# Two modulated layers with spatial gating, gated convolutions and branched attention

A Trainium2 kernel in raw Bass, and a series of changes to it. Each change is traced through the code, then its result is given.

The kernel streams fp32 weight pieces through four `raw` slots; ACT writes a high part to `w_hi`, DVE writes the remainder to `w_lo`, and four split slots feed the tensor engine. Each phase is a list of chunks whose token string sets the order of weight halves (`s`), modulation pieces (`m`) and evacuation steps (`E`) on the engines. For a phase in `H_OF`, DVE and ACT build 16 normalized and modulated tiles in `h_op`, each with a high and a low half, and the tensor engine accumulates a chunk into PSUM banks. Results of one chunk are evacuated while the next chunk is split, and chunks of kind `dn` are added into the resident `x`. Ordering between engines is by explicit semaphores, and most of their targets come from counts that are computed when the program is built.

## The inputs

The reference program's inputs, by name, type and shape:

~~~text
x: float32 [1, 256, 2048]
c: float32 [1, 2048]
mod_w: float32 [2, 2048, 12288]
mod_b: float32 [2, 12288]
norm_gain: float32 [2, 2, 2048]
ffn_w_up: float32 [2, 2048, 11264]
ffn_conv_w: float32 [2, 3, 11264]
ffn_conv_b: float32 [2, 11264]
ffn_w_down: float32 [2, 5632, 2048]
sgu_w_in: float32 [1, 2048, 8192]
sgu_v_gain: float32 [1, 4096]
sgu_w_s: float32 [1, 16, 128, 128]
sgu_b_s: float32 [1, 16, 128]
sgu_w_out: float32 [1, 4096, 2048]
kv_gain: float32 [2048]
kv_mod_w: float32 [2048, 4096]
kv_mod_b: float32 [4096]
w_kv: float32 [2048, 3072]
cmp_pos: float32 [2, 32, 128]
cmp_w1: float32 [2, 4096, 128]
cmp_w2: float32 [2, 128, 128]
k_gain: float32 [3, 128]
nsa_w_in: float32 [1, 2048, 2096]
nsa_q_gain: float32 [1, 128]
nsa_w_o: float32 [1, 2048, 2048]
~~~

## The kernel

This version passes the check below. Parts that the changes do not touch are left out, as marked.

~~~python
from contextlib import ExitStack
import numpy as np
import concourse.bass as bass
from concourse import mybir
P = 128
D = 2048
T = 256
KT = D // P
EPS = 1e-6
SGU_W = 2 * D
SGU_G = 16
D_FF = 11 * D // 4
FT = D_FF // P
NH, NKV, HD = 16, 4, 128
GRP = NH // NKV
CMP_LEN, CMP_STRIDE = 32, 16
NCMP = T // CMP_STRIDE - 1
NB = NKV * NCMP
NGATE = 3 * NH
BIG = 1e30
COLS = 512
TPC = COLS // P
KPP = 4
PIECE = KPP * COLS
SUB = PIECE // 2
RAW_SLOTS = 4
SPLIT_SLOTS = 4
HILO = 2 * T
F32, F32R = mybir.dt.float32, mybir.dt.float32r
ALU, ACT, AX = mybir.AluOpType, mybir.ActivationFunctionType, mybir.AxisListType
MODS = [("mod0", 0), ("mod0", 1), ("mod0", 2), ("mod0", 3), ("mod0", 4), ("mod0", 5), ("kv", 0), ("kv", 1),
        ("mod1", 0), ("mod1", 1), ("mod1", 2), ("mod1", 3), ("mod1", 4), ("mod1", 5)]
SH1_0, SC1_0, G1_0, SH2_0, SC2_0, G2_0, SH_KV, SC_KV, SH1_1, SC1_1, G1_1, SH2_1, SC2_1, G2_1 = range(14)
GAIN_OF = {SC1_0: 0, SC2_0: 1, SC_KV: 4, SC1_1: 2, SC2_1: 3}
C_MODB = 0
C_GAIN = C_MODB + len(MODS) * KT
C_VGAIN = C_GAIN + 5 * KT
C_CONVW = C_VGAIN + SGU_W // P
C_CONVB = C_CONVW + 2 * 3 * 2 * FT
C_KG = C_CONVB + 2 * 2 * FT
C_QG = C_KG + 3
C_POS = C_QG + 1
C_W2 = C_POS + 2 * CMP_LEN
N_SMALL = C_W2 + 2 * HD
DW = 16 + T
N_POS = 2 * DW + 2
PAT = {
    "P0": "sssEsEsEsssE",
    "P2": "sssEsEsEsmssEm",
    "P3": "sssEsEsEsmmssEm",
    "D0": "sssEsEsEsEss",
    "D3": "sssEsEsEsmmEssm",
    "F2": "sssEsEsEsEssmm",
    "F3": "sssEsEsEsEssmmm",
    "Q0": "sssEEsEsEs",
    "Q1": "sssEEsEsEsm",
    "H0": "mmmmmmmmE" + 4 * "ssm",
    "H": 4 * "ssm",
    "HE": "E" + 4 * "ssm",
    "G1": "smmE",
}
HALF_SETS = [(0, 0, "H0"), (1, 0, "H"), (1, 1, "HE"), (0, 1, "H"), (0, 2, "HE"), (1, 2, "H"), (1, 3, "HE"),
             (0, 3, "H")]
RUN_ENDS = [0, 2, 4, 6, 7]
RUN_STARTS = [0, 1, 3, 5, 7]
EVACUATE_V, FINISH_V = {}, {}
for run, hs in enumerate(RUN_ENDS):
    for i in range(4):
        for table_, at in ((EVACUATE_V, 8 * hs + 2 * i + 4), (FINISH_V, 8 * hs + 2 * i + 5)):
            key = ("head", at // 8, at % 8) if at < 64 else ("sgu_u0", 0, at - 64)
            table_.setdefault(key, []).append((run, hs, i))
QUARTERS = 4
READY_QUARTER = 3
def ready_after(k):
    return QUARTERS * READY_QUARTER + sum(2 if j in GAIN_OF else 1 for j in range(2, k + 1))
def mod_place(m):
    if m < 2 * KT:
        quarter, r = divmod(m, 2 * KT // QUARTERS)
        return r // TPC, TPC * quarter + r % TPC
    return divmod(m, KT)
class Chunk:
    def __init__(self, kind, loc, pattern, source):
        self.kind, self.loc, self.pattern, self.source = kind, loc, pattern, source
        self.tokens = PAT[pattern]
        self.nsub = self.tokens.count("s")
        self.n = {}
def is_looped(name, chunks):
    return len(chunks) >= 6 and name not in ("kv", "head")
def plan():
    phases = []
    def add(name, kinds, count, pattern, source):
        phases.append((name, [Chunk(kinds[i % len(kinds)], i // len(kinds), pattern, source)
                              for i in range(count)]))
# ... lines 94 to 123 left out
    for name, chunks in phases:
        for ch in chunks:
            ch.in_looped = is_looped(name, chunks)
            ch.n = dict(count)
            ch.piece_of, ch.kinds_of = [], []
            halves = 0
            for tok in ch.tokens:
                if tok == "m" or (tok == "s" and halves % 2 == 0):
                    ch.kinds_of.append("m" if tok == "m" else "w")
                halves += tok == "s"
                if tok != "E":
                    ch.piece_of.append(len(ch.kinds_of) - 1)
                else:
                    ch.piece_of.append(None)
            count["G"] += len(ch.kinds_of)
            pieces = [i for i, k in enumerate(ch.kinds_of) if k == "m"]
            if pieces and ch.in_looped:
                count["moved"] += 1
            for i, off in enumerate(pieces):
                if (count["M"] + i + 1) % KT == 0:
# ... lines 144 to 170 left out
def free_rule(ch):
    if ch.kind in ("v", "kvt"):
        return "vread", ch.n["vread"] + 1
    if ch.kind == "dn":
        return "xlow", TPC * (ch.n["xup"] + 1)
    return "zsum", ch.n["zsum"] + 1
class At:
    def __init__(self, first, second=None, it=None, back=0):
        self.first, self.second, self.it, self.back = first, second, it, back
    def val(self, f):
        a = f(self.first)
        if self.second is None:
            return a
        step = f(self.second) - a
        return a - step * self.back + self.it * step if step else a
    def static(self, f):
        assert self.second is None or f(self.first) == f(self.second)
        return f(self.first)
# ... lines 189 to 204 left out
PHASES, EVERY, TOTAL, MOD_END = plan()
BY_NAME = dict(PHASES)
ORDER = {ch.n["c"]: ch for ch in EVERY}
def build(nc, io, stop=None):
# ... lines 209 to 215 left out
    with ctx:
        def sb(name, shape, dt=F32):
            return ctx.enter_context(nc.sbuf_tensor(name, shape, dt))
        with nc.sbuf_tensor("attn_area", [P, KT * HILO], F32) as attn_area:
            pass
        h_op = sb("h_op", [P, KT, HILO], F32R)
        with nc.sbuf_tensor("mix_area", [P, KT * HILO], F32) as mix_area:
# ... lines 223 to 245 left out
        banks = ctx.enter_context(nc.psum_tensor("banks", [P, 8, 512], F32))
# ... lines 247 to 262 left out
        def sem(name):
            return ctx.enter_context(nc.semaphore(name))
# ... lines 265 to 355 left out
        def vec(slice_, kt):
            return modv[:, slice_, kt:kt + 1] if isinstance(kt, int) else modv[:, slice_, bass.ds(kt, 1)]
        def col(c0, i):
            return small[:, c0 + i:c0 + i + 1] if isinstance(i, int) else small[:, bass.ds(i + c0, 1)]
        H_OF = {"head": (SH1_0, SC1_0, True), "up00": (SH2_0, SC2_0, True), "kv": (SH_KV, SC_KV, True),
                "q": (SH1_1, SC1_1, False), "up10": (SH2_1, SC2_1, True)}
        H_ORDER = [n for n, _ in PHASES if n in H_OF]
        STAT_ORDER = [n for n in H_ORDER if H_OF[n][2]]
        FINISHED = {"sgu_o0": [G1_0], "sgu_o1": [SH2_0], "up00": [SC2_0], "dn00": [G2_0],
                    "up01": [SH_KV], "up02": [SC_KV], "kv": [SH1_1, SC1_1], "wo": [G1_1, SH2_1], "up10": [SC2_1],
                    "dn10": [G2_1]}
        GATE_OF = {"sgu_o0": G1_0, "sgu_o1": G1_0, "dn00": G2_0, "dn01": G2_0, "dn02": G2_0, "wo": G1_1,
                   "dn10": G2_1, "dn11": G2_1, "dn12": G2_1}
        PHASE_OF = {}
# ... lines 370 to 372 left out
        X_FROM = {"up00": "sgu_o1", "kv": "dn02", "up10": "wo"}
        def h_index(name):
            return H_ORDER.index(name)
# ... lines 376 to 388 left out
        def stages_at(name, cur, first, e):
            if cur.first.kind == "vh":
                return ()
            if first and (name in H_OF or name == "wo"):
                return range(4) if e == 0 else ()
            return range(4) if cur.first.kind == "gate" else (e,)
        def done_wait(eng, prev):
            eng.wait_ge(sub_done, prev.val(lambda c: c.n["S"] + c.nsub))
        UPDATES = {0: [(0, j) for j in range(TPC)], 1: [(1, j) for j in range(TPC)],
                   "all": [(0, 0), (0, 1), (1, 0), (0, 2), (1, 1), (0, 3), (1, 2), (1, 3)]}
        def h_tiles(e):
            return {0: range(0, 8), 1: range(8, 12), 2: range(12, 16), 3: range(0)}[e]
        def group(prev):
            return 4 * (prev.static(lambda c: c.n["c"] % 2))
        UNITS = [(h, qb) for h in range(NH) for qb in range(2)]
# ... lines 404 to 415 left out
        def scores(i):
            return area[:, 528 * (i % 4):528 * (i % 4) + 528]
        def both(ap, n):
            return ap.rearrange("p (b k) -> p b k", b=2)[:, :, 0:n]
        def probs_t(i):
            o = 2112 + 640 * (i % 2)
            return area[:, o:o + 640]
# ... lines 423 to 472 left out
        def attention_dve(dve):
# ... lines 474 to 506 left out
            for i in range(len(UNITS) + 4):
# ... lines 508 to 543 left out
                if 0 <= j < len(UNITS):
# ... lines 545 to 548 left out
                    dve.tensor_tensor(f, f, gates[:, qb, :].rearrange("p (b h) -> p h b", h=NH)[:, h, :],
                                      ALU.mult).then_inc(coef_ready, 1)
        def attention_pool(pool):
            for j in range(len(UNITS)):
                keys = P * (UNITS[j][1] + 1)
                pool.wait_ge(coef_ready, j + 1)
                for b, (o, n) in enumerate(((0, NCMP), (16, keys), (16 + T, keys))):
                    part = scores(j)[:, o:o + n]
                    last = pool.tensor_scalar(part, part, coef[:, 3 * j + b:3 * j + b + 1], None, ALU.mult)
                last.then_inc(weights_scaled, 1)
        def attention_pe(pe):
# ... lines 560 to 575 left out
            pe.matmul(banks[:, 5, 0:NB], ones[:, :], sq_c, start=True, stop=True).then_inc(square_sums, 1)
            pe.wait_ge(zsum, BY_NAME["q1"][-1].n["zsum"] + 1)
            for h in range(NH):
                if h % TPC == 0:
# ... lines 580 to 583 left out
            pe.wait_ge(rms_inverted, 2)
            pe.wait_ge(zsum, BY_NAME["gate"][0].n["zsum"] + 1)
            for r in range(2 * NKV):
                last = pe.matmul(banks[:, 4 + r // 2, T * (r % 2):T * (r % 2 + 1)],
# ... lines 588 to 602 left out
            def score(i):
                h, qb = UNITS[i]
                g, keys = h // GRP, P * (qb + 1)
                if i >= 2:
                    pe.wait_ge(scores_scaled, i - 1)
                query = q_raw[:, T * h + P * qb:T * h + P * (qb + 1)]
                pe.matmul(banks[:, i % 2, 0:keys], query, k_slc[:, T * g:T * g + keys], start=True, stop=True,
                          skip_group_check=True)
                pe.matmul(banks[:, i % 2, T:T + keys], query, k_win[:, T * g:T * g + keys], start=True,
                          stop=True, skip_group_check=True)
                pe.matmul(banks[:, 2 + i % 2, 0:NCMP], query, kcmp[:, NCMP * g:NCMP * (g + 1)], start=True,
                          stop=True, skip_group_check=True).then_inc(qk_done, 1)
            score(0)
            for i in range(len(UNITS) + 4):
# ... lines 617 to 633 left out
                if i >= 4:
# ... lines 635 to 646 left out
                    pe.matmul(out, vcmp[0:NCMP, HD * g:HD * (g + 1)], pt[0:NCMP, 512:640], start=False, stop=True,
                              skip_group_check=True).then_inc(pv_done, 1)
        def z_view(prev):
            kind = prev.first.kind
            if kind in ("ua", "uv"):
                return zpad[:, :, 2:T + 2]
            if kind == "u":
                return y4
            if kind == "q":
                o = TPC * T * prev.first.loc
                return q_raw[:, o:o + TPC * T].rearrange("p (j t) -> p j t", j=TPC)
            dst = {0: kc0, 1: vc0, 2: k_slc, 4: k_win}[prev.first.loc]
            return dst.rearrange("p (j t) -> p j t", j=4)
        def local(prev):
            phase = BY_NAME[PHASE_OF[id(prev.first)]]
            c0 = 0 if prev.first.kind == "v" else phase[0].n["c"]
            per = 2 if prev.first.kind in ("ua", "uv") else 1
            return prev.val(lambda c: (c.n["c"] - c0) // per)
        def act_tiles(prev):
            k = local(prev)
            return act_op[:, TPC * k:TPC * k + TPC, :] if isinstance(k, int) else \
                act_op[:, bass.ds(k * TPC, TPC), :]
        def v_bank(i, n):
            return banks[:, 2 * i + n, :].rearrange("p (c t) -> p c t", t=P)
        def v_tiles(k, n):
            return sv[:, 4 * k:4 * k + 4, P * n:P * (n + 1)]
        def conv_col(prev, tap, j):
            name = PHASE_OF[id(prev.first)]
            layer, part = int(name[2]), int(name[3])
            k = local(prev)
            base = (C_CONVB + layer * 2 * FT) if tap is None else C_CONVW + (layer * 3 + tap) * 2 * FT
            base += (FT if prev.first.kind == "uv" else 0) + 16 * part + j
            return small[:, base + 4 * k:base + 4 * k + 1] if isinstance(k, int) else \
                small[:, bass.ds(k * 4 + base, 1)]
        def blk_view(i):
            return blk_op[:, i * CMP_LEN * 2 * NB:(i + 1) * CMP_LEN * 2 * NB].rearrange(
                "p (l n) -> p l n", l=CMP_LEN)
        def mix_weights(dve):
# ... lines 685 to 695 left out
            for n in range(2):
                dve.tensor_scalar(w_sn[:, n, :, :], w_sT, vstat[:, 22 + n:23 + n], None, ALU.mult).then_inc(wsn, 1)
        def mix_tiles(dve, g):
            dve.wait_ge(mix_loaded, 32)
            for ct in range(SGU_W // P):
                dve.wait_ge(mixed, ct + 1)
                dve.scalar_tensor_tensor(
                    out=sv[:, ct, :].rearrange("p (n t) -> p n t", n=2),
                    in0=banks[:, g + ct % 4, 0:T].rearrange("p (n t) -> p n t", n=2), scalar=col(C_VGAIN, ct),
                    in1=b_sb[:, ct // 2, :].rearrange("p (o t) -> p o t", o=1).to_broadcast([P, 2, P]),
                    op0=ALU.mult, op1=ALU.add).then_inc(sv_ready, 1)
        block = ctx.enter_context(nc.Block())
        @block.sync
        def _(sp):
            def first_pieces(slots):
                for s in slots:
                    sp.dma_start(raw[:, s, :], io["stream"][s * P:(s + 1) * P, :]).then_inc(raw_loaded[s], 16)
            sp.dma_start(c_all[0:1, :], io["c"]).then_inc(c_loaded, 16)
            first_pieces((0, 1))
            sp.dma_start(x[:, :, :], io["x"].rearrange("p (k t) -> p k t", t=T)).then_inc(x_loaded, 16)
            first_pieces((2, 3))
            sp.dma_start(small[:, :], io["small"]).then_inc(small_loaded, 16)
            full = n_pieces // RAW_SLOTS
            with sp.Fori(1, full) as i:
                for s in range(RAW_SLOTS):
                    sp.wait_ge(stream, i * (2 * RAW_SLOTS) + (2 * (s + 1) - 2 * RAW_SLOTS))
                    sp.dma_start(raw[:, s, :], io["stream"][bass.ds(i * (RAW_SLOTS * P) + s * P, P), :]) \
                        .then_inc(raw_loaded[s], 16)
            for g in range(full * RAW_SLOTS, n_pieces):
                sp.wait_ge(stream, 2 * (g - RAW_SLOTS + 1))
                sp.dma_start(raw[:, g % RAW_SLOTS, :], io["stream"][g * P:(g + 1) * P, :]) \
                    .then_inc(raw_loaded[g % RAW_SLOTS], 16)
            last = phases[-1][1]
            if last[0].kind == "dn" and len(last) == 4:
                for i, ch in enumerate(last):
                    sp.wait_ge(xlow, TPC * (ch.n["xup"] + 1))
                    sp.dma_start(io["out"].rearrange("p (k t) -> p k t", t=T)[:, TPC * i:TPC * (i + 1), :],
                                 x[:, TPC * i:TPC * (i + 1), :]).then_inc(stored, 16)
                sp.wait_ge(stored, 64)
        @block.scalar
        def _(act):
# ... lines 737 to 747 left out
            act.activation(rstd[:, :], banks[:, 0, 0:T], ACT.Sqrt, scale=1.0 / D, bias=eps[:, :]) \
                .then_inc(rms_ok, 1)
            def split_hi(cur, u, tok):
                off, chunk = cur.first.piece_of[tok], cur.first
                slot = cur.static(lambda c: (c.n["G"] + off) % RAW_SLOTS)
                out = cur.static(lambda c: (c.n["S"] + u) % SPLIT_SLOTS)
                act.wait_ge(raw_loaded[slot], cur.val(lambda c: 16 * ((c.n["G"] + off) // RAW_SLOTS + 1)))
                if cur.second is not None or chunk.n["S"] + u >= SPLIT_SLOTS:
                    act.wait_ge(sub_done, cur.val(lambda c: c.n["S"] + u - SPLIT_SLOTS + 1))
                n = KT * NGATE if chunk.kind == "gate" else SUB
                half = (u % 2) * SUB
                act.activation(w_hi[:, out, 0:n], raw[:, slot, half:half + n], ACT.Copy).then_inc(hi_ready, 1)
            def evacuate_v(run, hs, i):
                k = 4 * BY_NAME["head"][hs].half + i
                if run < 2:
                    act.wait_ge(sub_done, 8 * hs + 2 * i + 2)
                    for n in range(2):
                        last = act.activation(v_tiles(k, n), v_bank(i, n), ACT.Copy)
                    last.then_inc(v_copied, 1)
                if run >= 3:
                    act.wait_ge(v_added, 4 * (run - 2) + i + 1)
                    for n in range(2):
                        last = act.activation(v_tiles(k, n), v_tiles(k, n), ACT.Gelu_apprx_tanh)
                    last.then_inc(vread, 1)
            def square_v(run, hs, i):
                if run < 3:
                    return
                k = 4 * BY_NAME["head"][hs].half + i
                done = 4 * (run - 3) + i
                act.wait_ge(h_ready, KT)
                act.wait_ge(vread, done + 1)
                for n in range(2):
                    if done:
                        act.wait_ge(vsq, 2 * done + n - 1)
                    act.activation(temp[:, n, 0:COLS].rearrange("p (c t) -> p c t", t=P), v_tiles(k, n),
                                   ACT.Square, accum_out=vstat[:, k + 8 * n:k + 8 * n + 1]).then_inc(vsq, 1)
            def make_h(name, tiles, fresh, ready):
                i = h_index(name)
                if fresh and name != "head":
                    k = STAT_ORDER.index(name)
                    act.wait_ge(xhalf, 3 * k)
                    for j in range(TPC):
                        act.wait_ge(xlow, TPC * BY_NAME[X_FROM[name]][3].n["xup"] + j + 1)
                        act.activation(y4[:, j, :], x[:, 3 * TPC + j, :], ACT.Square).then_inc(squared, 1)
                    act.wait_ge(summed, k + 1)
# ... lines 793 to 795 left out
                shift = H_OF[name][0]
                act.wait_ge(mod_ready, ready)
                for kt in tiles:
                    act.wait_ge(normed, KT * i + kt + 1)
                    act.activation(h_op[:, kt, 0:T], temp8[:, kt % 8, :], ACT.Identity, bias=vec(shift, kt)) \
                        .then_inc(h_hi, 1)
            def evacuate(e, name, cur, prev, first):
                kind = prev.first.kind
                g = group(prev)
                if e == 0 and kind in ("ua", "uv", "u", "kvf", "q", "cmp", "gate"):
                    done_wait(act, prev)
                    if kind == "cmp":
                        out, src = cmp_g[:, :].rearrange("p (i n) -> p i n", i=2), banks[:, g:g + 2, NB:2 * NB]
# ... lines 809 to 848 left out
                if e == 0 and kind == "kvt":
                    done_wait(act, prev)
                    dst = v_slc if prev.first.loc == 3 else v_win
                    act.activation(dst.rearrange("p (n c) -> p n c", n=2), banks[:, g:g + 2, :], ACT.Copy) \
# ... lines 853 to 863 left out
            def step(name, cur, prev, first):
                u, e = 0, 0
                if name == "head" and cur.first.hs == 5:
                    act.dma_start(w_sT, io["w_s"].rearrange("p (g t) -> p g t", g=SGU_G)).then_inc(mix_loaded, 16)
                    act.dma_start(b_sb, io["b_s"].rearrange("p (g t) -> p g t", g=SGU_G)).then_inc(mix_loaded, 16)
                for tok, t in enumerate(cur.first.tokens):
                    if t == "s":
                        split_hi(cur, u, tok)
                        if name in ("head", "sgu_u0"):
                            hs = cur.first.hs if name == "head" else cur.first.loc
                            for what in FINISH_V.get((name, hs, u), []):
                                square_v(*what)
                            for what in EVACUATE_V.get((name, hs, u), []):
                                evacuate_v(*what)
                        u += 1
                    elif t == "E":
                        if name == "head":
                            quarter = cur.first.loc
                            make_h(name, range(TPC * quarter, TPC * (quarter + 1)), first,
                                   READY_QUARTER * (quarter + 1))
                        for stage in stages_at(name, cur, first, e):
                            evacuate(stage, name, cur, prev, first)
                        if first and name in H_OF and name != "head":
# ... lines 887 to 890 left out
        def _(dve):
# ... lines 892 to 896 left out
            dve.memset(ones[:, :], 1.0).then_inc(consts_set, 1)
            def split_lo(cur, u, tok):
                off, chunk = cur.first.piece_of[tok], cur.first
                slot = cur.static(lambda c: (c.n["G"] + off) % RAW_SLOTS)
                out = cur.static(lambda c: (c.n["S"] + u) % SPLIT_SLOTS)
                dve.wait_ge(hi_ready, cur.val(lambda c: c.n["S"] + u + 1))
                n = KT * NGATE if chunk.kind == "gate" else SUB
                half = (u % 2) * SUB
                dve.tensor_tensor(w_lo[:, out, 0:n], raw[:, slot, half:half + n], w_hi[:, out, 0:n].bitcast(F32),
                                  ALU.subtract).then_inc(stream, 2 if chunk.kind == "gate" else 1)
            def mod_piece(cur, m, tok):
                off = cur.first.piece_of[tok]
                slot = cur.static(lambda c: (c.n["G"] + off) % RAW_SLOTS)
                dve.wait_ge(raw_loaded[slot], cur.val(lambda c: 16 * ((c.n["G"] + off) // RAW_SLOTS + 1)))
                looped = cur.first.in_looped
                slice_, kt = mod_place(cur.first.n["M"] + m)
                column = KT * slice_ + kt
                out = mod_col[:, m:m + 1] if looped else mod_sums[:, column:column + 1]
                if looped and m == 0:
                    dve.wait_ge(mod_moved, cur.val(lambda c: c.n["moved"]))
                dve.wait_ge(c_ready, 1)
                dve.tensor_tensor_reduce(raw[:, slot, :], raw[:, slot, :], c_all[:, :], 1.0, 0.0, ALU.mult, ALU.add,
                                         out).then_inc(stream, 2)
                of_chunk = cur.first.kinds_of.count("m")
                if m == of_chunk - 1:
                    if looped:
                        dve.wait_ge(stream, cur.val(lambda c: 2 * (c.n["G"] + off + 1)))
                        first_column = cur.val(lambda c: c.n["M"])
                        dst = mod_sums[:, first_column:first_column + of_chunk] if isinstance(first_column, int) \
                            else mod_sums[:, bass.ds(first_column, of_chunk)]
                        dve.tensor_copy(dst, mod_col[:, 0:of_chunk]).then_inc(mod_moved, 1)
            def add_v(run, hs, i):
                if run < 2:
                    return
                half = BY_NAME["head"][hs].half
                dve.wait_ge(sub_done, 8 * hs + 2 * i + 2)
                if run == 4:
                    dve.wait_ge(v_added, i + 1)
                else:
                    dve.wait_ge(v_copied, 4 * half + i + 1)
                for n in range(2):
                    part = v_tiles(4 * half + i, n)
                    last = dve.tensor_tensor(part, v_bank(i, n), part, ALU.add)
                last.then_inc(v_added, 1)
            def mod_vector(k, quarter=None):
                if quarter is None:
                    dve.wait_ge(stream, 2 * (MOD_END[k]["piece"] + 1))
# ... lines 944 to 946 left out
                else:
                    dve.wait_ge(stream, 2 * (BY_NAME["head"][2 * quarter].n["G"] + (0 if quarter else 2 * TPC)))
                    lo, n, ready = TPC * quarter, TPC, READY_QUARTER * (quarter + 1)
                out = modv[:, k, lo:lo + n]
                dve.tensor_tensor(out, out, small[:, C_MODB + KT * k + lo:C_MODB + KT * k + lo + n], ALU.add) \
                    .then_inc(mod_ready, 1)
                if k in GAIN_OF:
                    g = C_GAIN + KT * GAIN_OF[k] + lo
                    dve.wait_ge(mod_ready, ready - 1)
                    dve.scalar_tensor_tensor(out=out, in0=out, scalar=1.0, in1=small[:, g:g + n], op0=ALU.add,
                                             op1=ALU.mult).then_inc(mod_ready, 1)
            def invert_rms(k):
                dve.wait_ge(rms_ok, k + 1)
                dve.reciprocal(rstd[:, :], rstd[:, :]).then_inc(rstd_ok, 1)
            def make_h(name, tiles, fresh, ready):
                i = h_index(name)
                shift, scale, _ = H_OF[name]
                if fresh:
# ... lines 965 to 967 left out
                    dve.wait_ge(rstd_ok, k + 1)
                dve.wait_ge(mod_ready, ready)
                if name == "q":
                    dve.wait_ge(blk_lo, 2)
                def norm(kt):
                    if kt >= 8:
                        dve.wait_ge(h_ready, KT * i + kt - 7)
                    elif i:
                        dve.wait_ge(h_ready, KT * i)
                    dve.scalar_tensor_tensor(out=temp8[:, kt % 8, :], in0=x[:, kt, :], scalar=vec(scale, kt),
                                             in1=rstd[:, :], op0=ALU.mult, op1=ALU.mult).then_inc(normed, 1)
                def low(kt):
                    dve.wait_ge(h_hi, KT * i + kt + 1)
                    dve.scalar_tensor_tensor(out=h_op[:, kt, T:HILO], in0=temp8[:, kt % 8, :],
                                             scalar=vec(shift, kt), in1=h_op[:, kt, 0:T].bitcast(F32),
                                             op0=ALU.add, op1=ALU.subtract).then_inc(h_ready, 1)
                for kt in list(tiles)[:2]:
                    norm(kt)
                for kt in tiles:
                    if kt + 2 <= tiles[-1]:
                        norm(kt + 2)
                    low(kt)
            def evacuate(e, name, cur, prev, first):
                kind = prev.first.kind
                g = group(prev)
                if e == 0 and name == "sgu_u0" and cur.first.loc == 1:
                    mix_tiles(dve, group(cur))
                if e == 0 and kind in ("ua", "uv", "u", "kvf", "q", "cmp", "gate"):
                    dve.wait_ge(zlo, prev.val(lambda c: c.n["zlo"] + 1))
                    if kind == "cmp":
                        out, src = cmp_g[:, :].rearrange("p (i n) -> p i n", i=2), banks[:, g:g + 2, 0:NB]
                    elif kind == "gate":
                        out, src = gates_t, banks[0:NGATE, g, 0:T]
                    else:
                        out, src = z_view(prev), banks[:, g:g + 4, 0:T]
                    dve.tensor_tensor(out, src, out, ALU.add).then_inc(zsum, 1)
                if e == 1 and kind in ("ua", "uv"):
                    dve.wait_ge(zeroed, 1)
                    for j in range(TPC):
                        dve.wait_ge(tap2, prev.val(lambda c: TPC * c.n["tap2"]) + j + 1)
                        dve.scalar_tensor_tensor(
                            out=y4[:, j, :], in0=zpad[:, j, 1:1 + T], scalar=conv_col(prev, 1, j),
                            in1=y4[:, j, :], op0=ALU.mult, op1=ALU.add).then_inc(tap1, 1)
                    for j in range(TPC):
                        dve.wait_ge(tap1, prev.val(lambda c: TPC * c.n["tap1"]) + j + 1)
                        last = dve.scalar_tensor_tensor(
                            out=y4[:, j, :], in0=zpad[:, j, 0:T], scalar=conv_col(prev, 0, j),
                            in1=y4[:, j, :], op0=ALU.mult, op1=ALU.add)
                    last.then_inc(conv, 1)
                whole = first and name in H_OF
                if kind == "dn" and (e == 0 or e == 1 and not whole):
                    gate, n = GATE_OF[PHASE_OF[id(prev.first)]], prev.first.n["xup"]
                    if e == 0:
                        dve.wait_ge(mod_ready, ready_after(gate))
                        if n:
                            dve.wait_ge(xlow, TPC * n)
                    for part, j in UPDATES["all" if whole else e]:
                        if part:
                            dve.wait_ge(xup, TPC * n + j + 1)
                        elif j < TPC - 1:
                            dve.wait_ge(tile_done, (TPC - 1) * n + j + 1)
                        else:
                            done_wait(dve, prev)
                        kt = TPC * prev.first.loc + j
                        dve.scalar_tensor_tensor(
                            out=x[:, kt, :], in0=banks[:, g + j, T * part:T * (part + 1)], scalar=vec(gate, kt),
                            in1=x[:, kt, :], op0=ALU.mult, op1=ALU.add).then_inc(xlow if part else xup, 1)
                if kind == "uv" and first and e == 2:
                    dve.wait_ge(conv, prev.val(lambda c: c.n["conv"] + 1))
                    dve.wait_ge(gated, prev.val(lambda c: c.n["gated"]))
                    dve.tensor_tensor(y, y, gt, ALU.mult).then_inc(prod, 1)
                if kind == "uv" and first and e == 3:
                    dve.wait_ge(ahi, prev.val(lambda c: c.n["ahi"] + 1))
                    rows = act_tiles(prev)
                    dve.tensor_tensor(rows[:, :, T:HILO], y4, rows[:, :, 0:T].bitcast(F32), ALU.subtract) \
                        .then_inc(alo, 1)
                if e == 3 and first and name == "sgu_u0":
                    mix_weights(dve)
                if e == 3 and first and name == "wo":
                    attention_dve(dve)
            def step(name, cur, prev, first):
                u = m = e = 0
                for tok, t in enumerate(cur.first.tokens):
                    if t == "s":
                        split_lo(cur, u, tok)
                        if name in ("head", "sgu_u0"):
                            hs = cur.first.hs if name == "head" else cur.first.loc
                            for what in EVACUATE_V.get((name, hs, u), []):
                                add_v(*what)
                        u += 1
                    elif t == "m":
                        mod_piece(cur, m, tok)
                        m += 1
                        if name == "head" and first and m == 6:
                            invert_rms(0)
                    else:
                        if first and e == 0:
                            for k in FINISHED.get(name, []):
                                mod_vector(k)
                        if name == "head":
# ... lines 1068 to 1085 left out
        def _(pool):
# ... lines 1087 to 1090 left out
            def sum_squares(k, q):
# ... lines 1092 to 1094 left out
                name = STAT_ORDER[k]
                pool.wait_ge(xlow, TPC * (BY_NAME[X_FROM[name]][q].n["xup"] + 1))
                tiles = x[:, TPC * q:TPC * (q + 1), :].rearrange("p k t -> p (k t)")
                if n:
                    pool.wait_ge(xhalf, n)
                pool.tensor_tensor(y, tiles, tiles, ALU.mult).then_inc(xsq, 1)
                pool.wait_ge(xsq, n + 1)
                if n:
                    pool.wait_ge(xsum, n)
                pool.tensor_tensor(gt[:, 512:1024], y[:, 0:512], y[:, 512:1024], ALU.add).then_inc(xhalf, 1)
                pool.wait_ge(xhalf, n + 1)
                pool.tensor_tensor(gt[:, 256:512], gt[:, 512:768], gt[:, 768:1024], ALU.add).then_inc(xquarter, 1)
                pool.wait_ge(xquarter, n + 1)
                if q == 0:
                    pool.tensor_copy(gt[:, 0:256], gt[:, 256:512]).then_inc(xsum, 1)
                else:
                    pool.tensor_tensor(gt[:, 0:256], gt[:, 0:256], gt[:, 256:512], ALU.add).then_inc(xsum, 1)
            pool.wait_ge(mix_loaded, 32)
            pool.affine_select(out=w_sT, in_=w_sT, compare_op=ALU.is_ge, fill=0.0, base=0,
                               pattern=[[0, SGU_G], [1, P]], channel_multiplier=-1).then_inc(masked, 1)
            def step(name, cur, prev, first):
                kind = prev.first.kind if prev else None
                if kind == "u" or kind == "uv" and not first:
                    if kind == "uv":
                        pool.wait_ge(conv, prev.val(lambda c: c.n["conv"] + 1))
                        pool.wait_ge(gated, prev.val(lambda c: c.n["gated"]))
                        pool.tensor_tensor(y, y, gt, ALU.mult).then_inc(prod, 1)
                    else:
                        half = int(PHASE_OF[id(prev.first)][-1])
                        ct = 16 * half + TPC * prev.first.loc
                        pool.wait_ge(gated, prev.val(lambda c: c.n["gated"] + 1))
                        pool.wait_ge(sv_ready, ct + 4)
                        pool.tensor_tensor(y4, gt4, sv[:, ct:ct + 4, :], ALU.mult).then_inc(prod, 1)
                    pool.wait_ge(ahi, prev.val(lambda c: c.n["ahi"] + 1))
                    rows = act_tiles(prev)
# ... lines 1130 to 1135 left out
                if name == "kv" and not first and cur.first.loc in (3, 4):
                    i = cur.first.loc - 3
                    src = (kc0, vc0)[i]
                    pool.wait_ge(zsum, BY_NAME["kv"][i].n["zsum"] + 1)
                    if i:
                        pool.wait_ge(blk_lo, 1)
                    else:
                        pool.wait_ge(h_ready, KT * (h_index("kv") + 1))
                    for g in range(NKV):
                        token = src[:, g * T:(g + 1) * T].rearrange("p (n l) -> p l n", l=CMP_STRIDE)
# ... lines 1146 to 1159 left out
            walk(pool, phases, step)
        @block.tensor
        def _(pe):
            def operand_wait(name, u):
                if name == "wo":
                    pe.wait_ge(out_lo, 4 * (u + 1))
                if name == "cmp" and u == 0:
                    pe.wait_ge(blk_lo, 2)
                if name in H_OF and name != "head":
                    pe.wait_ge(h_ready, KT * h_index(name) + 2 * (u + 1))
                if u % 2:
                    return
                need = u // 2 + 1
                if name.startswith("dn"):
                    v = [c for c in BY_NAME["up" + name[2:]] if c.kind == "uv"]
                    pe.wait_ge(alo, v[need - 1].n["alo"] + 1)
                elif name.startswith("sgu_o"):
                    pe.wait_ge(alo, BY_NAME["sgu_u" + name[-1]][need - 1].n["alo"] + 1)
            pe.wait_ge(consts_set, 1)
            pe.wait_ge(c_loaded, 16)
# ... lines 1180 to 1189 left out
            def step(name, cur, prev, first):
# ... lines 1191 to 1209 left out
                for tok, t in enumerate(cur.first.tokens):
# ... lines 1211 to 1217 left out
                    if kind in ("v", "kvt", "vh"):
                        pair, g = (u, g) if kind != "vh" else (2 * cur.first.loc + u % 2, 2 * (u // 2))
                        fresh_k, last_k = 0, KT - 1
                        if kind == "vh":
# ... lines 1222 to 1224 left out
                            if u < 2:
                                pe.wait_ge(h_ready, 2 * (pair + 1))
                            if run and cur.first.hs == RUN_STARTS[run] and u % 2 == 0:
                                if run <= 2:
                                    pe.wait_ge(v_copied, 4 * (run - 1) + u // 2 + 1)
                                else:
                                    pe.wait_ge(v_added, 4 * (run - 3) + u // 2 + 1)
                        hi = w_hi[:, slot, :].rearrange("p (k c) -> p k c", k=2)
                        lo = w_lo[:, slot, :].rearrange("p (k c) -> p k c", k=2)
# ... lines 1234 to 1257 left out
                            rows = blk_view(i)[:, row, :]
                            pe.matmul(banks[:, g + i, 0:2 * NB], hi[:, k, :], rows, start=(row == 0), stop=False,
                                      skip_group_check=True)
                            last = pe.matmul(banks[:, g + i, 0:NB], lo[:, k, :], rows[:, 0:NB], start=False,
                                             stop=(row == CMP_LEN - 1), skip_group_check=True)
                    else:
                        hi = w_hi[:, slot, :].rearrange("p (k c) -> p k c", k=2)
                        lo = w_lo[:, slot, :].rearrange("p (k c) -> p k c", k=2)
                        last_kt = 2 * cur.first.nsub - 1
                        for j in range(TPC):
                            for k in range(2):
                                kt = 2 * u + k
                                pe.matmul(banks[:, g + j, :], hi[:, k, P * j:P * (j + 1)], operand[:, kt, :],
                                          start=(kt == 0), stop=False, skip_group_check=True)
                                last = pe.matmul(banks[:, g + j, 0:T], lo[:, k, P * j:P * (j + 1)],
                                                 operand[:, kt, 0:T], start=False, stop=(kt == last_kt),
                                                 skip_group_check=True)
                            if kind == "dn" and u == cur.first.nsub - 1 and j < TPC - 1:
                                last.then_inc(tile_done, 1)
                    last.then_inc(sub_done, 1)
                    u += 1
            def mix_pe(g):
                pe.wait_ge(vread, 8)
                for ct in range(SGU_W // P):
                    if ct >= 4:
                        pe.wait_ge(sv_ready, ct - 3)
                    for n in range(2):
                        if ct == 0:
                            pe.wait_ge(wsn, n + 1)
                        last = pe.matmul(banks[:, g + ct % 4, P * n:P * (n + 1)], sv[:, ct, P * n:P * (n + 1)],
                                         w_sn[:, n, ct // 2, :], start=True, stop=True, skip_group_check=True)
                    last.then_inc(mixed, 1)
                pe.wait_ge(sv_ready, SGU_W // P)
            walk(pe, phases, step)
def stream_pieces(a):
    def cut(w):
        n = w.shape[1] // COLS
        k = w.shape[0] // (KPP * P)
        return w.reshape(k, KPP, P, n, COLS).transpose(3, 0, 2, 1, 4).reshape(n, k, P, PIECE)
# ... lines 1297 to 1354 left out
    def tall(v):
        return np.ascontiguousarray(v.reshape(-1, P).T)
# ... lines 1357 to 1366 left out
def position_table():
    out = np.zeros((P, N_POS), np.float32)
    for qb in range(2):
        t = qb * P + np.arange(P)[:, None]
        d = t - (np.arange(NCMP) * CMP_STRIDE + CMP_LEN - 1)[None, :]
        out[:, DW * qb:DW * qb + NCMP] = np.where(d >= 0, d, BIG)
        d = t - np.arange(T)[None, :]
        out[:, DW * qb + 16:DW * (qb + 1)] = np.where(d >= 0, d, BIG)
        out[:, 2 * DW + qb] = t[:, 0] >= CMP_LEN - 1
    return out
def kernel(**inputs):
# ... lines 1378 to 1390 left out
    io = {n[3:]: nc.dram_tensor(n, v.shape, F32, kind="ExternalInput").ap() for n, v in arrays.items()}
    io["out"] = nc.dram_tensor("out_x", (P, KT * T), F32, kind="ExternalOutput").ap()
# ... lines 1393 to 1397 left out
~~~

## The check

Each version is built for the chip and then run in the instruction-level simulator with its race detector on. The run must end, and the outputs must be finite and agree with the reference within bounds. A version can fail by a data race (a PSUM bank conflict among them), a semaphore race, a deadlock, NaN or inf, wrong values, a read of memory that it has not written, or a refusal by the build. The simulator fills memory that was never written with NaN and refuses most reads of bytes that still belong to an earlier tile.

## Change 1, to the kernel above

~~~diff
--- before.py
+++ after.py
@@ -1264,11 +1264,27 @@
                         hi = w_hi[:, slot, :].rearrange("p (k c) -> p k c", k=2)
                         lo = w_lo[:, slot, :].rearrange("p (k c) -> p k c", k=2)
                         last_kt = 2 * cur.first.nsub - 1
+                        if first and u == 0 and name in H_OF:
+                            for k in range(2):
+                                if k:
+                                    pe.wait_ge(h_ready, KT * h_index(name) + 2)
+                                for j in range(TPC):
+                                    pe.matmul(banks[:, g + j, :], hi[:, k, P * j:P * (j + 1)], operand[:, k, :],
+                                              start=(k == 0), stop=False, skip_group_check=True)
+                                for j in range(TPC):
+                                    last = pe.matmul(banks[:, g + j, 0:T], lo[:, k, P * j:P * (j + 1)],
+                                                     operand[:, k, 0:T], start=False, stop=False,
+                                                     skip_group_check=True)
+                            last.then_inc(sub_done, 1)
+                            u += 1
+                            continue
                         for j in range(TPC):
                             for k in range(2):
                                 kt = 2 * u + k
                                 pe.matmul(banks[:, g + j, :], hi[:, k, P * j:P * (j + 1)], operand[:, kt, :],
                                           start=(kt == 0), stop=False, skip_group_check=True)
+                            for k in range(2):
+                                kt = 2 * u + k
                                 last = pe.matmul(banks[:, g + j, 0:T], lo[:, k, P * j:P * (j + 1)],
                                                  operand[:, kt, 0:T], start=False, stop=(kt == last_kt),
                                                  skip_group_check=True)
~~~

The first sub-step of each phase in `H_OF` other than `head` now runs its matmuls by `k` across all four banks, with an added `h_ready` wait before `k == 1`, and later sub-steps issue both `hi` products before the `lo` products. Two things are to be checked: whether each bank's `start` matmul precedes every product accumulated there, and whether the `continue` path keeps `sub_done` and `u` in step.

In the new path `start=(k == 0)` stands on the `hi` matmuls. The `k == 0` round issues four of them, one for each of banks `g` to `g + 3`, and only then the four `lo` matmuls on columns `0:T`. The Trainium skill, on the page "TensorE: Matmul & The Clock Gate", states that matmuls start and complete in program order. Each bank's `has_written` bits are therefore cleared once, by its own first product over all 512 columns, and its three later products accumulate. In the general loop the `hi` product with `kt == 0` still comes first in its bank. The added wait asks for `KT * h_index(name) + 2`, the count `operand_wait` already names for `u == 0`.

The `continue` belongs to `for tok, t in enumerate(cur.first.tokens)`. Before it, `last.then_inc(sub_done, 1)` and `u += 1` each run once, as they do at the end of the body. The skipped `tile_done` increment needs `kind == "dn"`, and the `dn` phases listed in `GATE_OF` are absent from `H_OF`. The phases in `H_OF` read 16 tiles, so `stop=False` on tiles 0 and 1 is right, and `sub_done` rises once per sub-step.

Verdict: it passes the check.

Result: the version passed the check.

## Change 2, on top of change 1

This one passes the check and is taken as given; some later changes start from it.

~~~diff
--- before.py
+++ after.py
@@ -50,8 +50,8 @@
     "P3": "sssEsEsEsmmssEm",
     "D0": "sssEsEsEsEss",
     "D3": "sssEsEsEsmmEssm",
-    "F2": "sssEsEsEsEssmm",
-    "F3": "sssEsEsEsEssmmm",
+    "F2": "sUssEsEsEsEssmm",
+    "F3": "sUssEsEsEsEssmmm",
     "Q0": "sssEEsEsEs",
     "Q1": "sssEEsEsEsm",
     "H0": "mmmmmmmmE" + 4 * "ssm",
@@ -63,10 +63,11 @@
              (0, 3, "H")]
 RUN_ENDS = [0, 2, 4, 6, 7]
 RUN_STARTS = [0, 1, 3, 5, 7]
-EVACUATE_V, FINISH_V = {}, {}
+COPY_V, ADD_V, GELU_V, SQUARE_V = {}, {}, {}, {}
 for run, hs in enumerate(RUN_ENDS):
     for i in range(4):
-        for table_, at in ((EVACUATE_V, 8 * hs + 2 * i + 4), (FINISH_V, 8 * hs + 2 * i + 5)):
+        for table_, late in ((COPY_V, 4), (ADD_V, 4), (GELU_V, 6), (SQUARE_V, 7)):
+            at = 8 * hs + 2 * i + late
             key = ("head", at // 8, at % 8) if at < 64 else ("sgu_u0", 0, at - 64)
             table_.setdefault(key, []).append((run, hs, i))
 QUARTERS = 4
@@ -131,7 +132,7 @@
                 if tok == "m" or (tok == "s" and halves % 2 == 0):
                     ch.kinds_of.append("m" if tok == "m" else "w")
                 halves += tok == "s"
-                if tok != "E":
+                if tok not in "EU":
                     ch.piece_of.append(len(ch.kinds_of) - 1)
                 else:
                     ch.piece_of.append(None)
@@ -757,13 +758,15 @@
                 n = KT * NGATE if chunk.kind == "gate" else SUB
                 half = (u % 2) * SUB
                 act.activation(w_hi[:, out, 0:n], raw[:, slot, half:half + n], ACT.Copy).then_inc(hi_ready, 1)
-            def evacuate_v(run, hs, i):
+            def copy_v(run, hs, i):
                 k = 4 * BY_NAME["head"][hs].half + i
                 if run < 2:
                     act.wait_ge(sub_done, 8 * hs + 2 * i + 2)
                     for n in range(2):
                         last = act.activation(v_tiles(k, n), v_bank(i, n), ACT.Copy)
                     last.then_inc(v_copied, 1)
+            def gelu_v(run, hs, i):
+                k = 4 * BY_NAME["head"][hs].half + i
                 if run >= 3:
                     act.wait_ge(v_added, 4 * (run - 2) + i + 1)
                     for n in range(2):
@@ -871,10 +874,12 @@
                         split_hi(cur, u, tok)
                         if name in ("head", "sgu_u0"):
                             hs = cur.first.hs if name == "head" else cur.first.loc
-                            for what in FINISH_V.get((name, hs, u), []):
+                            for what in SQUARE_V.get((name, hs, u), []):
                                 square_v(*what)
-                            for what in EVACUATE_V.get((name, hs, u), []):
-                                evacuate_v(*what)
+                            for what in COPY_V.get((name, hs, u), []):
+                                copy_v(*what)
+                            for what in GELU_V.get((name, hs, u), []):
+                                gelu_v(*what)
                         u += 1
                     elif t == "E":
                         if name == "head":
@@ -984,9 +989,29 @@
                 for kt in list(tiles)[:2]:
                     norm(kt)
                 for kt in tiles:
-                    if kt + 2 <= tiles[-1]:
+                    if kt + 2 <= tiles[-1] and not (fresh and kt == tiles[0]):
                         norm(kt + 2)
                     low(kt)
+                    if fresh and kt == tiles[0]:
+                        norm(kt + 2)
+            def update_x(which, prev):
+                g = group(prev)
+                gate, n = GATE_OF[PHASE_OF[id(prev.first)]], prev.first.n["xup"]
+                if which != 1:
+                    dve.wait_ge(mod_ready, ready_after(gate))
+                    if n:
+                        dve.wait_ge(xlow, TPC * n)
+                for part, j in UPDATES[which]:
+                    if part:
+                        dve.wait_ge(xup, TPC * n + j + 1)
+                    elif j < TPC - 1:
+                        dve.wait_ge(tile_done, (TPC - 1) * n + j + 1)
+                    else:
+                        done_wait(dve, prev)
+                    kt = TPC * prev.first.loc + j
+                    dve.scalar_tensor_tensor(
+                        out=x[:, kt, :], in0=banks[:, g + j, T * part:T * (part + 1)], scalar=vec(gate, kt),
+                        in1=x[:, kt, :], op0=ALU.mult, op1=ALU.add).then_inc(xlow if part else xup, 1)
             def evacuate(e, name, cur, prev, first):
                 kind = prev.first.kind
                 g = group(prev)
@@ -1014,24 +1039,8 @@
                             out=y4[:, j, :], in0=zpad[:, j, 0:T], scalar=conv_col(prev, 0, j),
                             in1=y4[:, j, :], op0=ALU.mult, op1=ALU.add)
                     last.then_inc(conv, 1)
-                whole = first and name in H_OF
-                if kind == "dn" and (e == 0 or e == 1 and not whole):
-                    gate, n = GATE_OF[PHASE_OF[id(prev.first)]], prev.first.n["xup"]
-                    if e == 0:
-                        dve.wait_ge(mod_ready, ready_after(gate))
-                        if n:
-                            dve.wait_ge(xlow, TPC * n)
-                    for part, j in UPDATES["all" if whole else e]:
-                        if part:
-                            dve.wait_ge(xup, TPC * n + j + 1)
-                        elif j < TPC - 1:
-                            dve.wait_ge(tile_done, (TPC - 1) * n + j + 1)
-                        else:
-                            done_wait(dve, prev)
-                        kt = TPC * prev.first.loc + j
-                        dve.scalar_tensor_tensor(
-                            out=x[:, kt, :], in0=banks[:, g + j, T * part:T * (part + 1)], scalar=vec(gate, kt),
-                            in1=x[:, kt, :], op0=ALU.mult, op1=ALU.add).then_inc(xlow if part else xup, 1)
+                if kind == "dn" and not (first and name in H_OF) and e < 2:
+                    update_x(e, prev)
                 if kind == "uv" and first and e == 2:
                     dve.wait_ge(conv, prev.val(lambda c: c.n["conv"] + 1))
                     dve.wait_ge(gated, prev.val(lambda c: c.n["gated"]))
@@ -1052,9 +1061,12 @@
                         split_lo(cur, u, tok)
                         if name in ("head", "sgu_u0"):
                             hs = cur.first.hs if name == "head" else cur.first.loc
-                            for what in EVACUATE_V.get((name, hs, u), []):
+                            for what in ADD_V.get((name, hs, u), []):
                                 add_v(*what)
                         u += 1
+                    elif t == "U":
+                        if prev.first.kind == "dn":
+                            update_x("all", prev)
                     elif t == "m":
                         mod_piece(cur, m, tok)
                         m += 1
~~~

## Change 3, on top of change 2

~~~diff
--- before.py
+++ after.py
@@ -1178,7 +1178,7 @@
                 if name == "cmp" and u == 0:
                     pe.wait_ge(blk_lo, 2)
                 if name in H_OF and name != "head":
-                    pe.wait_ge(h_ready, KT * h_index(name) + 2 * (u + 1))
+                    pe.wait_ge(h_ready, KT * h_index(name) + (2 * (u + 1) if u else 1))
                 if u % 2:
                     return
                 need = u // 2 + 1
~~~

The tensor engine's `h_ready` wait before sub-step 0 of phases in `H_OF` other than `head` now asks for one finished tile instead of two. Two things are to be checked: whether every read of `h_op` tile 1 in that sub-step comes after a wait for the second `h_ready` increment, and whether the first increment implies that both halves of tile 0 are written.

For the first chunk, `u == 0` takes the path under `if first and u == 0 and name in H_OF`. Its `k == 0` round reads `operand[:, 0, :]` and `operand[:, 0, 0:T]` only. Before any `k == 1` matmul stands `pe.wait_ge(h_ready, KT * h_index(name) + 2)`, so tile 1 is read behind the second increment. `h_op` is the moving operand there; the stationary one is `hi` or `lo`, so an early weight load touches no tile. Sub-steps 1 to 7 keep `2 * (u + 1)`, ending at 16. Later chunks of the phase follow that wait on the same engine, and the count only rises, so their tile 1 is finished too.

`low(kt)` on DVE waits `h_hi` for `KT * i + kt + 1`, which ACT raises by the instruction that writes `h_op[:, kt, 0:T]`. It then writes `h_op[:, kt, T:HILO]` and raises `h_ready`. The Trainium skill's page "PSUM — Partial Sum Buffer" calls the VectorE queue strict FIFO, and the loop runs tile 0 before tile 1. Count `KT * i + 1` therefore means that both halves of tile 0 are written.

Verdict: it passes the check.

Result: the version passed the check.

## Change 4, on top of change 2

~~~diff
--- before.py
+++ after.py
@@ -761,7 +761,7 @@
             def copy_v(run, hs, i):
                 k = 4 * BY_NAME["head"][hs].half + i
                 if run < 2:
-                    act.wait_ge(sub_done, 8 * hs + 2 * i + 2)
+                    act.wait_ge(sub_done, 8 * hs + 2 * i + 2 if hs else 5 + i)
                     for n in range(2):
                         last = act.activation(v_tiles(k, n), v_bank(i, n), ACT.Copy)
                     last.then_inc(v_copied, 1)
@@ -1178,7 +1178,7 @@
                 if name == "cmp" and u == 0:
                     pe.wait_ge(blk_lo, 2)
                 if name in H_OF and name != "head":
-                    pe.wait_ge(h_ready, KT * h_index(name) + 2 * (u + 1))
+                    pe.wait_ge(h_ready, KT * h_index(name) + (2 * (u + 1) if u else 1))
                 if u % 2:
                     return
                 need = u // 2 + 1
~~~

The change makes `copy_v` wait for `sub_done` of `5 + i` in the first half set, and lowers the sub-step 0 `h_ready` wait of later `H_OF` phases from two tiles to one. Two things are to be checked: whether PE can reach each new `sub_done` value while ACT waits in `copy_v`, and whether reads of `h_op` tile 1 still follow the second `h_ready` increment.

`RUN_ENDS[0]` is 0, so only run 0 takes `5 + i`. `v_bank(i, n)` is bank `2 * i + n`, filled by sub-steps `2 * i` and `2 * i + 1`, which needs `sub_done` of 2, 4, 6, 8. The new targets are 5, 6, 7, 8, so none is too low. `COPY_V` places the copies at 4, 6, 8, 10: behind `split_hi` of sub-steps 4 and 6 of half set 0, and 0 and 2 of half set 1. ACT has then issued 5, 7, 9 and 11 high halves, enough for each target. DVE's `add_v` returns for `run < 2`, so the low halves follow. PE's `v_copied` waits begin in half set 1, after eight sub-steps that need none of these copies. ACT always gets its count.

For the lowered wait, the first chunk's `k == 0` round uses tile 0 alone, and `pe.wait_ge(h_ready, KT * h_index(name) + 2)` precedes the `k == 1` round. One increment covers tile 0, since `low(0)` waits for ACT's half through `h_hi` before writing its own. Later chunks run after the wait for all 16 tiles at `u == 7`.

Verdict: it passes the check.

Result: the version passed the check.

## Change 5, to the kernel above

~~~diff
--- before.py
+++ after.py
@@ -984,9 +984,29 @@
                 for kt in list(tiles)[:2]:
                     norm(kt)
                 for kt in tiles:
-                    if kt + 2 <= tiles[-1]:
+                    if kt + 2 <= tiles[-1] and not (fresh and kt == tiles[0]):
                         norm(kt + 2)
                     low(kt)
+                    if fresh and kt == tiles[0]:
+                        norm(kt + 2)
+            def update_x(which, prev):
+                g = group(prev)
+                gate, n = GATE_OF[PHASE_OF[id(prev.first)]], prev.first.n["xup"]
+                if which != 1:
+                    dve.wait_ge(mod_ready, ready_after(gate))
+                    if n:
+                        dve.wait_ge(xlow, TPC * n)
+                for part, j in UPDATES[which]:
+                    if part:
+                        dve.wait_ge(xup, TPC * n + j + 1)
+                    elif j < TPC - 1:
+                        dve.wait_ge(tile_done, (TPC - 1) * n + j + 1)
+                    else:
+                        done_wait(dve, prev)
+                    kt = TPC * prev.first.loc + j
+                    dve.scalar_tensor_tensor(
+                        out=x[:, kt, :], in0=banks[:, g + j, T * part:T * (part + 1)], scalar=vec(gate, kt),
+                        in1=x[:, kt, :], op0=ALU.mult, op1=ALU.add).then_inc(xlow if part else xup, 1)
             def evacuate(e, name, cur, prev, first):
                 kind = prev.first.kind
                 g = group(prev)
@@ -1014,24 +1034,8 @@
                             out=y4[:, j, :], in0=zpad[:, j, 0:T], scalar=conv_col(prev, 0, j),
                             in1=y4[:, j, :], op0=ALU.mult, op1=ALU.add)
                     last.then_inc(conv, 1)
-                whole = first and name in H_OF
-                if kind == "dn" and (e == 0 or e == 1 and not whole):
-                    gate, n = GATE_OF[PHASE_OF[id(prev.first)]], prev.first.n["xup"]
-                    if e == 0:
-                        dve.wait_ge(mod_ready, ready_after(gate))
-                        if n:
-                            dve.wait_ge(xlow, TPC * n)
-                    for part, j in UPDATES["all" if whole else e]:
-                        if part:
-                            dve.wait_ge(xup, TPC * n + j + 1)
-                        elif j < TPC - 1:
-                            dve.wait_ge(tile_done, (TPC - 1) * n + j + 1)
-                        else:
-                            done_wait(dve, prev)
-                        kt = TPC * prev.first.loc + j
-                        dve.scalar_tensor_tensor(
-                            out=x[:, kt, :], in0=banks[:, g + j, T * part:T * (part + 1)], scalar=vec(gate, kt),
-                            in1=x[:, kt, :], op0=ALU.mult, op1=ALU.add).then_inc(xlow if part else xup, 1)
+                if kind == "dn" and not (first and name in H_OF) and e < 2:
+                    update_x(e, prev)
                 if kind == "uv" and first and e == 2:
                     dve.wait_ge(conv, prev.val(lambda c: c.n["conv"] + 1))
                     dve.wait_ge(gated, prev.val(lambda c: c.n["gated"]))
~~~

The change moves the `dn` update of `x` into a function `update_x`, called from `evacuate` outside the first chunk of `H_OF` phases, and places one `norm` after the first `low` in a fresh `make_h`. Two things are to be checked: whether the `normed` and `h_ready` counts still match their tiles, and whether every `dn` chunk, including one before an `H_OF` phase, gets its `xup` and `xlow` updates.

In a fresh `make_h` DVE now issues `norm(0)`, `norm(1)`, `low(0)`, `norm(2)`, `norm(3)`, `low(1)`. The norms still run in tile order with one `normed` each, and so do the lows with one `h_ready` each. `low(0)` needs `h_hi` of `KT * i + 1`, which of the norms needs only `norm(0)`. The counts still name their tiles.

`evacuate` calls `update_x(e, prev)` only under `not (first and name in H_OF)`, and no other line calls it, so `UPDATES["all"]` is never used. The last `dn` chunk before `up00` is `BY_NAME["sgu_o1"][3]`, whose update falls in the first chunk of `up00`. It gets none, and `xlow` stays at `TPC * n`, with `n` that chunk's `n["xup"]`.

ACT's `make_h` for `up00` waits `xlow` for `TPC * n + 1` before squaring the first of the last four tiles, so its next Sqrt is never reached. `up00` has index 1 in `STAT_ORDER`; DVE's `invert_rms(1)` waits `rms_ok` of 2, while only the initial Sqrt has raised it, to 1. DVE waits for ACT's second increment, and ACT waits for an `xlow` that only DVE could raise: a deadlock.

Verdict: it deadlocks.

Result: the version deadlocked.

~~~text
DeadlockException: Deadlock detected!
simulate(): machine quiescent with 26 timeline(s) still parked — deadlock:
  Core 0: DVE waits for ACT, ACT waits for DVE.
  The program has branches, so an instruction said to be still to come may never run.
  Core 0: DVE is stuck at I-5424 (Reciprocal, kernel.py:960): rms_ok (Sem130) is 1 and must be >= 2. ACT I-913 (Activation, kernel.py:794) would 
~~~
